# A change to a kernel

A Trainium2 kernel in Tile. Each change is traced through the code before it is run; then its result is given, and at the end why.

## The inputs

From the reference program:

~~~python
D_MODEL = 1024
BATCH = 1
SEQ = 1024
DEPTH = 1
HEAD_DIM = 64
NSA_HEADS = 8
NSA_GROUPS = 2
NSA_REP = NSA_HEADS // NSA_GROUPS
CMP_BLOCK = 32
CMP_STRIDE = 16
CMP_HIDDEN = 256
SEL_BLOCK = 64
SEL_TOPK = 16
NSA_WINDOW = 512
NSA_QBLOCK = 128
SWA_HEADS = 8
SWA_KV_HEADS = 2
SWA_REP = SWA_HEADS // SWA_KV_HEADS
SWA_WINDOW = 128
SWA_QBLOCK = 128
D_FF = 4 * D_MODEL
NUM_BUCKETS = 32
MAX_DISTANCE = 1024
N_BIAS_HEADS = NSA_HEADS + SWA_HEADS
RMS_EPS = 1e-6
NSA_Q_DIM = NSA_HEADS * HEAD_DIM
NSA_KV_DIM = NSA_GROUPS * HEAD_DIM
SWA_Q_DIM = SWA_HEADS * HEAD_DIM
SWA_KV_DIM = SWA_KV_HEADS * HEAD_DIM
IN_SIZES = (NSA_Q_DIM,) + (NSA_KV_DIM,) * 6 + (3 * NSA_HEADS, SWA_Q_DIM, SWA_KV_DIM, SWA_KV_DIM, D_MODEL, D_MODEL)
IN_DIM = int(sum(IN_SIZES))
IN_OFFSETS = tuple(int(o) for o in np.cumsum(IN_SIZES)[:-1])
kernel_name = 'hybrid_nsa_swa_sink_gated_block'
_drawn_inputs = setup_inputs
def setup_inputs(seed: int = 0) -> dict:
    key = jax.random.key(seed)
    ks = jax.random.split(key, 20)
    nrm = lambda k, shape, scale: jax.random.normal(k, shape, jnp.float32) * scale
    gain = lambda k: 1.0 + nrm(k, (DEPTH, D_MODEL), 0.05)
    cin = CMP_BLOCK * HEAD_DIM
    return {
        'x': nrm(ks[0], (BATCH, SEQ, D_MODEL), 1.0),
        'norm_mix_pre': gain(ks[1]),
        'norm_mix_post': gain(ks[2]),
        'norm_mlp_pre': gain(ks[3]),
        'norm_mlp_post': gain(ks[4]),
        'w_in': nrm(ks[5], (DEPTH, D_MODEL, IN_DIM), D_MODEL ** -0.5),
        'cmp_pos_k': nrm(ks[6], (DEPTH, CMP_BLOCK, HEAD_DIM), 0.5),
        'cmp_w1_k': nrm(ks[7], (DEPTH, cin, CMP_HIDDEN), cin ** -0.5),
        'cmp_w2_k': nrm(ks[8], (DEPTH, CMP_HIDDEN, HEAD_DIM), CMP_HIDDEN ** -0.5),
        'cmp_pos_v': nrm(ks[9], (DEPTH, CMP_BLOCK, HEAD_DIM), 0.5),
        'cmp_w1_v': nrm(ks[10], (DEPTH, cin, CMP_HIDDEN), cin ** -0.5),
        'cmp_w2_v': nrm(ks[11], (DEPTH, CMP_HIDDEN, HEAD_DIM), CMP_HIDDEN ** -0.5),
        'attn_sinks': nrm(ks[12], (DEPTH, SWA_HEADS), 0.5),
        'rel_bias': nrm(ks[13], (NUM_BUCKETS, N_BIAS_HEADS), 0.5),
        'w_up_nsa': nrm(ks[14], (DEPTH, NSA_Q_DIM, D_MODEL), NSA_Q_DIM ** -0.5),
        'w_up_swa': nrm(ks[15], (DEPTH, SWA_Q_DIM, D_MODEL), SWA_Q_DIM ** -0.5),
        'w_out': nrm(ks[16], (DEPTH, D_MODEL, D_MODEL), D_MODEL ** -0.5),
        'w_mlp_in': nrm(ks[17], (DEPTH, D_MODEL, D_FF), D_MODEL ** -0.5),
        'w_mlp_out': nrm(ks[18], (DEPTH, D_FF, D_MODEL), D_FF ** -0.5),
    }
def setup_inputs(seed=0):
    import zlib
    import numpy as np
    out = dict(_drawn_inputs(seed))
    spreads = {}
    factors = {'attn_sinks': 8.0}
    for name, (base, spread) in spreads.items():
        noise = np.random.default_rng([zlib.crc32(name.encode()), seed]).standard_normal(out[name].shape)
        drawn = base * np.exp(spread * noise) if base else spread * noise
        out[name] = jnp.asarray(drawn.astype(out[name].dtype))
    for name, factor in factors.items():
        out[name] = (out[name] * factor).astype(out[name].dtype)
    return out
~~~

## The kernel

This version passes the check below. Parts that the changes do not touch are left out, as marked.

~~~python
from contextlib import ExitStack
import concourse.bass as bass
import concourse.tile as tile
from concourse import mybir
from concourse.masks import make_identity
from concourse._compat import with_exitstack
F32 = mybir.dt.float32
F32R = mybir.dt.float32r
AF = mybir.ActivationFunctionType
ALU = mybir.AluOpType
PSUM = bass.MemoryType.PSUM
DRAM = bass.MemoryType.DRAM
P = 128
T = 1024
D = 1024
NB = T // P
HD = 64
FF = 4096
# ... lines 19 to 24 stand in the diff
def tile_hybrid_block(ctx: ExitStack, tc: tile.TileContext, x, norm_mix_pre, norm_mix_post, norm_mlp_pre,
                      norm_mlp_post, w_in, cmp_pos_k, cmp_w1_k, cmp_w2_k, cmp_pos_v, cmp_w1_v, cmp_w2_v,
                      attn_sinks, rel_bias, w_up_nsa, w_up_swa, w_out, w_mlp_in, w_mlp_out, onehot, out):
    nc = tc.nc
    x, out, w_in = x[0], out[0], w_in[0]
    w_up_nsa, w_up_swa, w_out, w_mlp_in, w_mlp_out = (w[0] for w in (w_up_nsa, w_up_swa, w_out, w_mlp_in, w_mlp_out))
    def pool(name, bufs=1, side="left", space=None):
        kw = {} if space is None else {"space": space}
        if space is not DRAM:
            kw["reuse_waits"] = "tile"
        if space is None:
            kw["side"] = side
        return tc.tile_pool(name=name, bufs=bufs, **kw)
    const = ctx.enter_context(pool("const"))
    wp = ctx.enter_context(pool("w"))
    dram = ctx.enter_context(pool("dram", space=DRAM))
    bias_d = dram.tile([16, 1792], F32, name="bias_d")
    rep_d = [dram.tile([8, P, n], F32, name=f"rep{n}_d") for n in (1152, 256, 384)]
    gate_d = dram.tile([2 * D, T], F32, name="gate_d")
    o_d = dram.tile([D, T], F32, name="o_d")
    def load_bcast(dst, vec):
        nc.sync.dma_start(dst, bass.AP(tensor=vec.tensor, offset=vec.offset, ap=[[0, P], [1, vec.shape[-1]]]))
    def split(h, l, src, h_eng="act", l_eng="dve"):
        if h_eng == "act":
            nc.scalar.activation(h, src, AF.Copy)
        else:
            nc.vector.tensor_copy(h, src)
        eng = nc.vector if l_eng == "dve" else nc.gpsimd
        eng.tensor_tensor(l, src, h.bitcast(F32), op=ALU.subtract)
    nw = [0]
    def load_w(parts, shape, hb=3):
        raw = wp.tile([P] + shape, F32, name="wraw", tag="wraw", bufs=2)
        for sl, ap in parts:
            nc.sync.dma_start(raw[sl] if sl is not None else raw, ap)
        h = wp.tile([P] + shape, F32R, name="wh", tag="wh", bufs=hb)
        l = wp.tile([P] + shape, F32R, name="wl", tag="wl", bufs=hb)
        nw[0] += 1
        split(h, l, raw, l_eng="dve" if nw[0] % 2 else "pool")
        return h, l
    def load_wcols(w, c0, n=P, hb=3):
        return load_w([(None, w[:, c0:c0 + n].rearrange("(k p) c -> p k c", p=P))], [w.shape[0] // P, n], hb)
    def mm3(ps, ah, al, bh, bl, first, last):
        nc.tensor.matmul(ps, ah, bh, start=first, stop=False)
        nc.tensor.matmul(ps, ah, bl, start=False, stop=False)
        nc.tensor.matmul(ps, al, bh, start=False, stop=last)
# ... lines 70 to 74 left out
    load_bcast(sink, attn_sinks)
    nsink = const.tile([P, 8], F32, name="nsink")
    nc.vector.tensor_scalar(nsink, sink, -1.0, None, op0=ALU.mult)
    cmask = const.tile([P, 120], F32, name="cmask")
    nc.gpsimd.memset(cmask, 0.0)
    nc.gpsimd.affine_select(cmask, cmask, pattern=[[-16, 120]], compare_op=ALU.is_ge, fill=MASKED,
                            base=56 * 16 - 31, channel_multiplier=1)
    def rstd_of(tp, ss):
        t = tp.tile([P, 1], F32, name="rs_t", tag="rs_t", bufs=3)
        nc.vector.tensor_scalar(t, ss, 1.0 / D, EPS, op0=ALU.mult, op1=ALU.add)
        s = tp.tile([P, 1], F32, name="rs_s", tag="rs_s", bufs=3)
        nc.scalar.activation(s, t, AF.Sqrt)
        r = tp.tile([P, 1], F32, name="rs_r", tag="rs_r", bufs=3)
        nc.vector.reciprocal(r, s)
        a = tp.tile([P, 1], F32, name="rs_a", tag="rs_a", bufs=3)
        nc.vector.scalar_tensor_tensor(a, r, t, r, op0=ALU.mult, op1=ALU.mult)
        nc.vector.tensor_scalar(a, a, -0.5, 1.5, op0=ALU.mult, op1=ALU.add)
        o = tp.tile([P, 1], F32, name="rs_o", tag="rs_o", bufs=3)
        nc.vector.tensor_tensor(o, r, a, op=ALU.mult)
        return o
    def transpose_split(ps_pool, tag, u, th, tl, b0, bufs):
        for k0 in range(0, NB, 4):
            pt = ps_pool.tile([P, 4, P], F32, name="pt", tag=tag, bufs=bufs)
            for j in range(4):
                nc.tensor.transpose(pt[:, j, :], u[:, (k0 + j) * P:(k0 + j + 1) * P], ident)
            split(th[:, k0:k0 + 4, b0:b0 + P], tl[:, k0:k0 + 4, b0:b0 + P], pt)
    def proj(ps_alloc, wh, wl, th, tl, c):
        ps = ps_alloc()
        for k in range(NB):
            mm3(ps, wh[:, k, :], wl[:, k, :], th[:, k, c * 512:(c + 1) * 512], tl[:, k, c * 512:(c + 1) * 512],
                k == 0, k == NB - 1)
        return ps
    with ExitStack() as s_u:
# ... lines 108 to 139 stand in the diff
                nc.sync.dma_start(rb, rel_bias)
# ... lines 141 to 147 stand in the diff
                nc.vector.tensor_copy(strips[:, 1408 + 128:1408 + 256], strips[:, 896:1024])
                nc.gpsimd.dma_start(bias_d, strips)
                src = bias_d[:, :]
                for rep, h0, z0 in zip(rep_d, (0, 0, 8), (0, 1152, 1408)):
                    n = rep.shape[2]
                    nc.gpsimd.dma_start(rep, bass.AP(tensor=src.tensor, offset=src.offset + h0 * 1792 + z0,
# ... lines 154 to 173 stand in the diff
                                dst = xg[par * HD:(par + 1) * HD, g, c * 256:(c + 1) * 256]
                                src = pv4[g * HD:(g + 1) * HD, par, :]
                                if par:
                                    nc.scalar.activation(dst, src, AF.Copy)
                                else:
# ... lines 179 to 196 stand in the diff
                            jj = q4 * 4 + j
                            v, j8 = divmod(jj, 8)
                            ah, al = (t[v].rearrange("p g n j -> p (g n) j")[:, v:v + 127, j8] for t in (xh, xl))
                            mm3(hp[:127, :256], ah, al, w1h[:, j, :], w1l[:, j, :], jj == 0, jj == 15)
                    hs = tp.tile([P, 256], F32, name="hs", tag="hs", bufs=2)
                    nc.vector.tensor_copy(hs[:127, :], hp[:127, :256])
                    g1 = tp.tile([P, 256], F32, name="g1", tag="g1", bufs=2)
                    nc.scalar.activation(g1[:127, :], hs[:127, :], AF.Square)
                    nc.vector.tensor_scalar(g1[:127, :], g1[:127, :], GELU_C * 0.044715, GELU_C, op0=ALU.mult, op1=ALU.add)
                    nc.vector.tensor_tensor(g1[:127, :], g1[:127, :], hs[:127, :], op=ALU.mult)
# ... lines 207 to 225 stand in the diff
                        split(kch, kcl, ps[:, :P].rearrange("p (g n) -> p g n", g=2))
# ... lines 227 to 259 stand in the diff
            ps_s = lambda: pp.tile([P, 512], F32, name="s", tag="s", bufs=3)
            ps_t = lambda: pp.tile([P, 4, P], F32, name="pt", tag="pt", bufs=2)
            ps_o = lambda: pp.tile([P, 512], F32, name="o", tag="o", bufs=1)
            def gate_steps():
                for ch in range(16):
                    wh, wl = load_wcols(w_in, C_GATE + ch * P)
                    for c in range(2):
                        ps = proj(ps_mm, wh, wl, uh, ul, c)
                        g = st.tile([P, 512], F32, name="gst", tag="gst", bufs=2)
                        nc.scalar.activation(g, ps, AF.Copy)
                        nc.gpsimd.dma_start(gate_d[ch * P:(ch + 1) * P, c * 512:(c + 1) * 512], g)
# ... lines 271 to 274 left out
            def fill(amount):
                credit[0] += amount
                while credit[0] >= 1.0:
                    credit[0] -= 1.0
                    next(filler, None)
            def q_proj(qp, c0, tag, bufs):
                wh, wl = load_wcols(w_in, c0)
                qa = qp.tile([P, T], F32R, name="qa", tag=tag, bufs=bufs)
                qb = qp.tile([P, T], F32R, name="qb", tag=tag, bufs=bufs)
                for c in range(2):
                    ps = proj(ps_mm, wh, wl, uh, ul, c)
                    cs = slice(c * 512, (c + 1) * 512)
                    lo, hi = slice(0, HD), slice(HD, P)
                    nc.scalar.activation(qa[lo, cs], ps[lo, :], AF.Copy, scale=0.125)
                    nc.vector.scalar_tensor_tensor(qa[hi, cs], ps[lo, :], 0.125, qa[lo, cs].bitcast(F32),
                                                   op0=ALU.mult, op1=ALU.subtract)
                    nc.scalar.activation(qb[hi, cs], ps[hi, :], AF.Copy, scale=0.125)
                    nc.vector.scalar_tensor_tensor(qb[lo, cs], ps[hi, :], 0.125, qb[hi, cs].bitcast(F32),
                                                   op0=ALU.mult, op1=ALU.subtract)
                return [qa, qb]
            def k_proj(kp, parts, tag, bufs):
                wr = w_in.rearrange("(k p) c -> p k c", p=P)
                wh, wl = load_w([((slice(None), slice(None), slice(a, b)), wr[:, :, c:c + b - a]) for a, b, c in parts],
                                [NB, P])
                res = [(kp.tile([P, T], F32R, name="kh", tag=tag + "h", bufs=bufs),
                        kp.tile([P, T], F32R, name="kl", tag=tag + "l", bufs=bufs)) for _ in range(2)]
                lo, hi = slice(0, HD), slice(HD, P)
                for c in range(2):
                    ps = proj(ps_mm, wh, wl, uh, ul, c)
                    cs = slice(c * 512, (c + 1) * 512)
# ... lines 305 to 310 left out
            def scores(ep, etag, ew, ebufs, qs, qcol, chunks, inits):
# ... lines 312 to 315 left out
                for r in range(4):
                    e = ep.tile([P, ew], F32, name="e", tag=etag, bufs=ebufs)
                    prev, off = inits[r], 0
                    for ci, (kh, kl, w, bias) in enumerate(chunks):
# ... lines 320 to 322 left out
                        if ci == len(chunks) - 1:
                            acc = nm[:, r:r + 1]
                        else:
                            acc = ep.tile([P, 1], F32, name="nm0", tag="nm0", bufs=4)
# ... lines 327 to 330 left out
                    nc.scalar.activation(e[:, :n], e[:, :n], AF.Exp, scale=-1.0, bias=nm[:, r:r + 1],
                                         accum_out=sm[:, r:r + 1])
# ... lines 333 to 337 left out
            def attend(ep, es, off, rows, o, v, first, last):
                pt = ps_t()
                for r in range(4):
                    nc.tensor.transpose(pt[:rows, r, :], es[r][:, off:off + rows], ident)
                th = ep.tile([P, 512], F32R, name="th", tag="th", bufs=2)
                tl = ep.tile([P, 512], F32R, name="tl", tag="tl", bufs=2)
                ptf = pt.rearrange("p a b -> p (a b)")
                split(th[:rows, :], tl[:rows, :], ptf[:rows, :])
                nc.tensor.matmul(o, v, th[:rows, :], start=first, stop=False)
                nc.tensor.matmul(o, v, tl[:rows, :], start=False, stop=last)
            def put_o(o, row0, i):
                oh_ = st.tile([HD, 512], F32, name="osb", tag="osb", bufs=2)
                nc.scalar.activation(oh_, o[HD:P, :], AF.Copy)
                nc.vector.tensor_tensor(oh_, o[0:HD, :], oh_, op=ALU.add)
                nc.gpsimd.dma_start(o_d[row0:row0 + 256, i * P:(i + 1) * P].rearrange("(h d) t -> d h t", d=HD),
                                    oh_.rearrange("d (h t) -> d h t", h=4))
# ... lines 354 to 359 left out
            with ExitStack() as s0:
                qp = s0.enter_context(pool("swa"))
                bsw = qp.tile([P, 8, 256], F32, name="bsw")
                load_strip(bsw, rep_d[2], 0, 256)
                ks = k_proj(qp, [(0, P, C_KB)], "k", 2)
                for g in range(2):
                    qs = q_proj(qp, C_QS + g * 256, "q", 8) + q_proj(qp, C_QS + g * 256 + 128, "q", 8)
                    kh, kl = ks[g]
                    for i in range(NB):
                        k0, y0 = (0, 128) if i == 0 else ((i - 1) * P, 0)
                        n = (i + 1) * P - k0
                        es, nm, sm = scores(
                            qp, "e", 256, 8, qs, slice(i * P, (i + 1) * P),
                            [(kh[:, k0:k0 + n], kl[:, k0:k0 + n], n, lambda r: bsw[:, g * 4 + r, y0:])],
                            [nsink[:, g * 4 + r:g * 4 + r + 1] for r in range(4)])
                        w = qp.tile([P, 4], F32, name="w", tag="wgt", bufs=4)
                        nc.vector.tensor_tensor(w, nm, sink[:, g * 4:g * 4 + 4], op=ALU.add)
                        nc.scalar.activation(w, w, AF.Exp)
                        nc.vector.tensor_tensor(w, w, sm, op=ALU.add)
                        nc.vector.reciprocal(w, w)
                        weigh(es, n, w)
                        o = ps_o()
                        for kb in range(k0 // P, i + 1):
# ... lines 383 to 389 stand in the diff
                for g in range(2):
                    bn = qp.tile([P, 4, T], F32, name="bn", tag="bn", bufs=1)
                    load_strip(bn, rep_d[0], g * 4, T)
                    bfar = qp.tile([P, 4, P], F32, name="bfar", tag="bfar", bufs=1)
                    load_strip(bfar, rep_d[1], g * 4, P)
                    (ksh, ksl), (kwh, kwl) = k_proj(qp, [(0, HD, C_KS + g * HD), (HD, P, C_KW + g * HD)], "k", 2)
                    qs = q_proj(qp, C_QN + g * 256, "q", 4) + q_proj(qp, C_QN + g * 256 + 128, "q", 4)
                    for i in range(NB):
                        qc = slice(i * P, (i + 1) * P)
                        kend = (i + 1) * P
                        y0 = 896 - P * i
                        o = ps_o()
                        ones = [1e30] * 4
                        def weights(sm, br):
# ... lines 404 to 406 left out
                            nc.vector.tensor_tensor(w, w, gsig[:, i, br, g * 4:g * 4 + 4], op=ALU.mult)
# ... lines 408 to 411 left out
                        ec = qp.tile([P, 4, HD], F32, name="ec", tag="ec", bufs=2)
                        for r in range(4):
                            sl = ps[:, r * HD:(r + 1) * HD]
                            nc.tensor.matmul(sl, qs[r][:, qc], kch[:, g, :], start=True, stop=False)
                            nc.tensor.matmul(sl, qs[r][:, qc], kcl[:, g, :], start=False, stop=True)
                        for r in range(4):
                            nc.vector.tensor_tensor_reduce(
                                out=ec[:, r, :], in0=ps[:, r * HD:(r + 1) * HD], in1=cmask[:, 56 - 8 * i:120 - 8 * i],
                                scale=-1.0, scalar=1e20, op0=ALU.add, op1=ALU.min, accum_out=nm[:, r:r + 1])
                        for r in range(4):
                            nc.scalar.activation(ec[:, r, :], ec[:, r, :], AF.Exp, scale=-1.0, bias=nm[:, r:r + 1],
                                                 accum_out=sm[:, r:r + 1])
                        w = weights(sm, 0)
                        nc.vector.tensor_tensor(ec, ec, w[:, :, None].to_broadcast([P, 4, HD]), op=ALU.mult)
                        attend(qp, [ec[:, r, :] for r in range(4)], 0, HD, o,
                               vcc[:, g].rearrange("p a d -> p (a d)"), True, False)
                        if i < 4:
                            chunks = [(kwh[:, 0:kend], kwl[:, 0:kend], kend, lambda r: bn[:, r, y0:])]
# ... lines 430 to 434 left out
                        es, nm, sm = scores(qp, "e", T, 5, qs, qc, chunks, ones)
# ... lines 436 to 438 left out
                                   False, False)
                        chunks = []
                        for c0 in range(0, kend, 512):
                            n = min(512, kend - c0)
                            chunks.append((ksh[:, c0:c0 + n], ksl[:, c0:c0 + n], n,
                                           lambda r, c0=c0, n=n: bn[:, r, y0 + c0:y0 + c0 + n]))
                        es, nm, sm = scores(qp, "e", T, 5, qs, qc, chunks, ones)
                        weigh(es, kend, weights(sm, 1))
                        for kb in range(i + 1):
# ... lines 448 to 480 stand in the diff
                                  w_up_nsa[:, cs].rearrange("(k p) c -> p k c", p=P)),
                                 ((slice(None), slice(4, 8), slice(None)),
# ... lines 483 to 489 stand in the diff
                for c in range(2):
                    ts = slice(c * 512, (c + 1) * 512)
                    t = []
                    for b in (1, 0):
                        ps = ps_any()
                        for k in range(4):
                            kk = b * 4 + k
                            mm3(ps, wh[:, kk, :], wl[:, kk, :], oh_[kk][:, ts], ol_[kk][:, ts], k == 0, k == 3)
                        tt = dp.tile([P, 512], F32, name="tt", tag="tt", bufs=4)
                        nc.vector.tensor_tensor(tt, ps, sig[b][:, ts], op=ALU.mult)
# ... lines 500 to 580 stand in the diff
                if last:
                    ab = acc[:, b, :]
                    sq = ap.tile([P, D], F32, name="sq", tag="sq", bufs=1)
                    ss = ap.tile([P, 1], F32, name="ss3", tag="ss3", bufs=3)
# ... lines 585 to 598 stand in the diff
_OUTS = [((1, 1024, 1024), 'float32')]
def _onehot():
    import numpy as np
    m = np.zeros((32, 1024), np.float32)
    for d in range(1024):
        b = d if d < 16 else 16 + max(k for k in range(16) if d ** 16 >= 64 ** k * 16 ** 16)
        m[b, 1023 - d] = 1.0
    return m
def kernel(**inputs):
# ... lines 608 to 614 left out
    for name in _INS + ['onehot']:
        a = _onehot() if name == 'onehot' else _np.ascontiguousarray(inputs[name])
        arrays[f"in_{name}_dram"] = a
        args.append(nc.dram_tensor(f"in_{name}_dram", a.shape, _mybir.dt.from_np(a.dtype), kind="ExternalInput").ap())
    for i, (shape, dtype) in enumerate(_OUTS):
        dt = _mybir.dt.from_np(_np.dtype(dtype))
        args.append(nc.dram_tensor(f"out_{i}_dram", shape, dt, kind="ExternalOutput").ap())
# ... lines 622 to 626 left out
~~~

## The check

Each version is built for the chip and then run in the instruction-level simulator with its race detector on. The run must end, and the outputs must be finite and agree with the reference within bounds. A version can fail by a data race, a semaphore race, a deadlock, NaN or inf, wrong values, a read of memory that it has not written, or a refusal by the build. The simulator fills memory that was never written with NaN and refuses most reads of bytes that still belong to an earlier tile. Tile gives a tile its slot at its first write; tiles of one tag take their slots in the order in which the code first writes them, while other ready work may be reordered; a deadlock over slots is found when the kernel is built.

## Change 1, to the kernel above

~~~diff
--- before.py
+++ after.py
@@ -19,6 +19,7 @@
 EPS = 1e-6
 MASKED = -1e30
 GELU_C = 0.7978845608028654
+XB = 3
 C_QN, C_KC, C_VC, C_KS, C_VS, C_KW, C_VW, C_G = 0, 512, 640, 768, 896, 1024, 1152, 1280
 C_QS, C_KB, C_VB, C_GATE = 1304, 1816, 1944, 2072
 @with_exitstack
@@ -108,32 +109,37 @@
         up = s_u.enter_context(pool("u", side="right"))
         uh = up.tile([P, NB, T], F32R, name="uh")
         ul = up.tile([P, NB, T], F32R, name="ul")
-        pv = s_u.enter_context(pool("pv"))
+        st = s_u.enter_context(pool("st", side="right"))
+        s_pv = s_u.enter_context(ExitStack())
+        pv = s_pv.enter_context(pool("pv", side="right"))
         vn = pv.tile([P, NB, 4, 2, HD], F32R, name="vn")
         kch = pv.tile([P, 2, HD], F32R, name="kch")
         kcl = pv.tile([P, 2, HD], F32R, name="kcl")
         vcc = pv.tile([HD, 2, 2, HD], F32R, name="vcc")
         gsig = pv.tile([P, NB, 3, 8], F32, name="gsig")
-        st = s_u.enter_context(pool("st"))
-        s_vs = s_u.enter_context(ExitStack())
-        vsp = s_vs.enter_context(pool("vs"))
+        s_vs = s_pv.enter_context(ExitStack())
+        vsp = s_vs.enter_context(pool("vs", side="right"))
         vsw = vsp.tile([P, NB, 2, 2, HD], F32R, name="vsw")
         with ExitStack() as s:
             pp = s.enter_context(pool("ps0", space=PSUM))
-            ps_any = lambda: pp.tile([P, 512], F32, name="ps", tag="ps", bufs=6)
+            ps_mm = lambda: pp.tile([P, 512], F32, name="mm", tag="mm", bufs=2)
+            ps_v = lambda: pp.tile([P, 512], F32, name="v", tag="v", bufs=2)
+            ps_h = lambda: pp.tile([P, 512], F32, name="hid", tag="hid", bufs=2)
+            ps_x = lambda: pp.tile([P, 512], F32, name="px", tag="pt", bufs=2)
             with ExitStack() as s0:
                 tp = s0.enter_context(pool("t0"))
                 gB = tp.tile([P, D], F32, name="gB")
-                load_bcast(gB, norm_mix_pre)
                 for b in range(NB):
                     xt = tp.tile([P, D], F32, name="xt", tag="xt", bufs=4)
                     nc.sync.dma_start(xt, x[b * P:(b + 1) * P, :])
+                    if b == 0:
+                        load_bcast(gB, norm_mix_pre)
                     u = tp.tile([P, D], F32, name="u", tag="u", bufs=3)
                     ss = tp.tile([P, 1], F32, name="ss", tag="ss", bufs=3)
                     nc.scalar.activation(u, xt, AF.Square, accum_out=ss)
                     r = rstd_of(tp, ss)
                     nc.vector.scalar_tensor_tensor(u, xt, r, gB, op0=ALU.mult, op1=ALU.mult)
-                    transpose_split(pp, "ps", u, uh, ul, b * P, 6)
+                    transpose_split(pp, "pt", u, uh, ul, b * P, 2)
                 oh = tp.tile([32, T], F32, name="oh")
                 nc.sync.dma_start(oh, onehot)
                 rb = tp.tile([32, 16], F32, name="rb")
@@ -141,7 +147,7 @@
                 strips = tp.tile([16, 1792], F32, name="strips")
                 nc.gpsimd.memset(strips, MASKED)
                 for c in range(2):
-                    ps = ps_any()
+                    ps = ps_x()
                     nc.tensor.matmul(ps[:16, :], rb, oh[:, c * 512:(c + 1) * 512], start=True, stop=True)
                     nc.vector.tensor_copy(strips[:, c * 512:(c + 1) * 512], ps[:16, :])
                 nc.vector.tensor_copy(strips[:, 1152 + 128:1152 + 255], strips[:, 512:639])
@@ -154,20 +160,22 @@
                                                      ap=[[1792, 8], [0, P], [1, n]]))
             with ExitStack() as s0:
                 tp = s0.enter_context(pool("cmp"))
+                vt = s0.enter_context(pool("v"))
                 zero = tp.tile([P, 256], F32, name="zero")
                 nc.gpsimd.memset(zero, 0.0)
-                for which, (c0, pos, w1, w2) in enumerate(((C_KC, cmp_pos_k, cmp_w1_k, cmp_w2_k),
-                                                           (C_VC, cmp_pos_v, cmp_w1_v, cmp_w2_v))):
+                srcs = ((C_KC, cmp_pos_k, cmp_w1_k, cmp_w2_k), (C_VC, cmp_pos_v, cmp_w1_v, cmp_w2_v))
+                def cmp_in(which):
+                    c0, pos, _, _ = srcs[which]
                     pr = tp.tile([16, P], F32, name="pr", tag="pr", bufs=2)
                     nc.sync.dma_start(pr, pos[0].rearrange("(a b) d -> a (b d)", b=2))
-                    pps = ps_any()
+                    pps = ps_x()
                     nc.tensor.transpose(pps[:, :16], pr, ident[:16, :16])
                     posT = tp.tile([P, 16], F32, name="posT", tag="posT", bufs=2)
                     nc.vector.tensor_copy(posT, pps[:, :16])
                     wh, wl = load_wcols(w_in, c0)
                     xg = tp.tile([P, 2, 512], F32, name="xg", tag="xg", bufs=1)
                     for c in range(2):
-                        ps = proj(ps_any, wh, wl, uh, ul, c)
+                        ps = proj(ps_mm, wh, wl, uh, ul, c)
                         pv4 = ps.rearrange("p (t two) -> p two t", two=2)
                         for g in range(2):
                             for par in range(2):
@@ -179,18 +187,21 @@
                                     nc.vector.tensor_copy(dst, src)
                     xh, xl = [], []
                     for v in range(2):
-                        xa = tp.tile([P, 2, 64, 8], F32, name="xa", tag="xa", bufs=2)
+                        xa = tp.tile([P, 2, 64, 8], F32, name="xa", tag="xa", bufs=1)
                         pb = posT[:, v * 8:(v + 1) * 8]
                         pbb = bass.AP(tensor=pb.tensor, offset=pb.offset, ap=[list(pb.ap[0]), [0, P], [1, 8]])
                         nc.vector.tensor_tensor(xa.rearrange("p g n j -> p (g n) j"),
                                                 xg.rearrange("p g (n j) -> p (g n) j", j=8), pbb, op=ALU.add)
-                        h = tp.tile([P, 2, 64, 8], F32R, name="xh", tag="xh", bufs=2)
-                        l = tp.tile([P, 2, 64, 8], F32R, name="xl", tag="xl", bufs=2)
+                        h = tp.tile([P, 2, 64, 8], F32R, name="xh", tag="xh", bufs=XB)
+                        l = tp.tile([P, 2, 64, 8], F32R, name="xl", tag="xl", bufs=XB)
                         split(h, l, xa)
                         xh.append(h)
                         xl.append(l)
-                    hp = ps_any()
-                    w1r = w1[0].rearrange("(a p) c -> p a c", p=P)
+                    return xh, xl
+                def cmp_hidden(which, xs):
+                    xh, xl = xs
+                    hp = ps_h()
+                    w1r = srcs[which][2][0].rearrange("(a p) c -> p a c", p=P)
                     for q4 in range(4):
                         w1h, w1l = load_w([(None, w1r[:, q4 * 4:(q4 + 1) * 4, :])], [4, 256])
                         for j in range(4):
@@ -207,19 +218,23 @@
                     nc.scalar.activation(g1[:127, :], g1[:127, :], AF.Tanh)
                     nc.vector.tensor_scalar(g1[:127, :], g1[:127, :], 0.5, 0.5, op0=ALU.mult, op1=ALU.add)
                     nc.vector.tensor_tensor(hs[:127, :], hs[:127, :], g1[:127, :], op=ALU.mult)
-                    hth = tp.tile([P, 2, 2, HD], F32R, name="hth", tag="hth", bufs=2)
-                    htl = tp.tile([P, 2, 2, HD], F32R, name="htl", tag="htl", bufs=2)
+                    return hs
+                def cmp_out(which, hs):
+                    w2 = srcs[which][3]
+                    hth = tp.tile([P, 2, 2, HD], F32R, name="hth", tag="hth", bufs=1)
+                    htl = tp.tile([P, 2, 2, HD], F32R, name="htl", tag="htl", bufs=1)
                     nc.vector.tensor_copy(hth, zero.rearrange("p (a b c) -> p a b c", a=2, b=2))
                     nc.vector.tensor_copy(htl, zero.rearrange("p (a b c) -> p a b c", a=2, b=2))
                     for c in range(2):
-                        tps = ps_any()
+                        tps = ps_x()
                         nc.tensor.transpose(tps[:, :127], hs[:127, c * P:(c + 1) * P], ident[:127, :127])
-                        split(hth[:, c, :, :63], htl[:, c, :, :63], tps[:, :P].rearrange("p (g n) -> p g n", g=2)[:, :, :63])
+                        split(hth[:, c, :, :63], htl[:, c, :, :63],
+                              tps[:, :P].rearrange("p (g n) -> p g n", g=2)[:, :, :63])
                     w2r = w2[0].rearrange("(a p) d -> p a d", p=P)
                     if which == 0:
                         w2h, w2l = load_w([((slice(None), slice(None), e), w2r) for e in (slice(0, HD), slice(HD, P))],
                                           [2, P])
-                        ps = ps_any()
+                        ps = ps_h()
                         for c in range(2):
                             mm3(ps[:, :P], w2h[:, c, :], w2l[:, c, :], hth[:, c].rearrange("p g n -> p (g n)"),
                                 htl[:, c].rearrange("p g n -> p (g n)"), c == 0, c == 1)
@@ -227,33 +242,47 @@
                     else:
                         w2h, w2l = load_w([(None, w2r)], [2, HD])
                         for g in range(2):
-                            ps = ps_any()
+                            ps = ps_h()
                             for c in range(2):
                                 mm3(ps[:HD, :HD], hth[:, c, g, :], htl[:, c, g, :], w2h[:, c, :], w2l[:, c, :],
                                     c == 0, c == 1)
                             split(vcc[:, g, 0, :], vcc[:, g, 1, :], ps[:HD, :HD])
-            with ExitStack() as s0:
-                tp = s0.enter_context(pool("v"))
                 NV = 408
-                vh = tp.tile([P, NB, NV], F32R, name="vh")
-                vl = tp.tile([P, NB, NV], F32R, name="vl")
+                vh = vt.tile([P, NB, NV], F32R, name="vh")
+                vl = vt.tile([P, NB, NV], F32R, name="vl")
                 wr = w_in.rearrange("(k p) c -> p k c", p=P)
-                for k2 in range(4):
-                    raw = tp.tile([P, 2, NV], F32, name="vraw", tag="vraw", bufs=2)
-                    ks = slice(2 * k2, 2 * k2 + 2)
-                    nc.sync.dma_start(raw[:, :, 0:128], wr[:, ks, C_VS:C_VS + 128])
-                    nc.sync.dma_start(raw[:, :, 128:280], wr[:, ks, C_VW:C_VW + 152])
-                    nc.sync.dma_start(raw[:, :, 280:408], wr[:, ks, C_VB:C_VB + 128])
-                    split(vh[:, ks, :], vl[:, ks, :], raw)
-                for b in range(NB):
-                    ps = ps_any()
+                def v_weights():
+                    for k in range(NB):
+                        raw = wp.tile([P, NV], F32, name="vraw", tag="wraw", bufs=2)
+                        nc.sync.dma_start(raw[:, 0:128], wr[:, k, C_VS:C_VS + 128])
+                        nc.sync.dma_start(raw[:, 128:280], wr[:, k, C_VW:C_VW + 152])
+                        nc.sync.dma_start(raw[:, 280:408], wr[:, k, C_VB:C_VB + 128])
+                        split(vh[:, k, :], vl[:, k, :], raw, l_eng="pool" if k % 2 else "dve")
+                def v_block(b):
+                    ps = ps_v()
                     bs = slice(b * P, (b + 1) * P)
                     for k in range(NB):
                         mm3(ps[:, :NV], uh[:, k, bs], ul[:, k, bs], vh[:, k, :], vl[:, k, :], k == 0, k == NB - 1)
                     split(vn[:, b, :, 0, :], vn[:, b, :, 1, :], ps[:, 0:256].rearrange("p (a d) -> p a d", a=4))
                     split(vsw[:, b, :, 0, :], vsw[:, b, :, 1, :], ps[:, 280:408].rearrange("p (a d) -> p a d", a=2))
-                    nc.scalar.activation(gsig[:, b].rearrange("p c h -> p h c"),
-                                         ps[:, 256:280].rearrange("p (h c) -> p h c", c=3), AF.Sigmoid)
+                    nc.vector.tensor_copy(gsig[:, b].rearrange("p c h -> p h c"),
+                                          ps[:, 256:280].rearrange("p (h c) -> p h c", c=3))
+                xk = cmp_in(0)
+                xv = cmp_in(1)
+                v_weights()
+                v_block(0)
+                hk = cmp_hidden(0, xk)
+                v_block(1)
+                v_block(2)
+                hv = cmp_hidden(1, xv)
+                v_block(3)
+                v_block(4)
+                cmp_out(0, hk)
+                v_block(5)
+                cmp_out(1, hv)
+                v_block(6)
+                v_block(7)
+                nc.scalar.activation(gsig, gsig, AF.Sigmoid)
         with ExitStack() as s:
             pp = s.enter_context(pool("ps1", space=PSUM))
             ps_mm = lambda: pp.tile([P, 512], F32, name="mm", tag="mm", bufs=2)
@@ -383,7 +412,7 @@
                             attend(qp, es, kb * P - k0, P, o, vsw[:, kb, g].rearrange("p a d -> p (a d)"),
                                    kb == k0 // P, kb == i)
                         put_o(o, 512 + g * 256, i)
-                        fill(0.4)
+                        fill(0.25)
             s_vs.close()
             with ExitStack() as s0:
                 qp = s0.enter_context(pool("nsa"))
@@ -448,33 +477,30 @@
                             attend(qp, es, kb * P, P, o, vn[:, kb, g].rearrange("p a d -> p (a d)"),
                                    False, kb == i)
                         put_o(o, g * 256, i)
-                        fill(0.35 * (i + 1))
+                        fill(22 / 72 * (i + 1))
+            s_pv.close()
+            s_ot = ctx.enter_context(ExitStack())
+            op = s_ot.enter_context(pool("ot"))
+            oh_ = [op.tile([P, T], F32R, name=f"oh{k}") for k in range(8)]
+            ol_ = [op.tile([P, T], F32R, name=f"ol{k}") for k in range(8)]
+            for k in (4, 5, 6, 7, 0, 1, 2, 3):
+                if k < 4 and k % 2 == 0:
+                    fill(3.0)
+                raw = wp.tile([P, T], F32, name="oraw", tag="wraw", bufs=2)
+                nc.sync.dma_start(raw, o_d[k * P:(k + 1) * P, :])
+                split(oh_[k], ol_[k], raw, l_eng="dve" if k % 2 else "pool")
             for _ in filler:
                 pass
     with ExitStack() as s:
+        yp = [s.enter_context(pool("y0", side="right"))]
+        s_y1 = s.enter_context(ExitStack())
+        yp.append(s_y1.enter_context(pool("y1", side="right")))
+        yh = [p.tile([P, NB, 512], F32R, name="yh", tag="yh") for p in yp]
+        yl = [p.tile([P, NB, 512], F32R, name="yl", tag="yl") for p in yp]
         pp = s.enter_context(pool("ps2", space=PSUM))
-        ps_any = lambda: pp.tile([P, 512], F32, name="ps", tag="ps", bufs=8)
-        s_e = s.enter_context(ExitStack())
-        ep = s_e.enter_context(pool("etmp"))
-        gpost = ep.tile([P, D], F32, name="gpost")
-        load_bcast(gpost, norm_mix_post)
-        gpre = ep.tile([P, D], F32, name="gpre")
-        load_bcast(gpre, norm_mlp_pre)
-        s_y1 = s_e.enter_context(ExitStack())
-        y1p = s_y1.enter_context(pool("y1"))
-        s_y0 = s_y1.enter_context(ExitStack())
-        y0p = s_y0.enter_context(pool("y0"))
-        yh = [p.tile([P, NB, 512], F32R, name="yh", tag="yh") for p in (y0p, y1p)]
-        yl = [p.tile([P, NB, 512], F32R, name="yl", tag="yl") for p in (y0p, y1p)]
-        with ExitStack() as s0:
-            op = s0.enter_context(pool("ot", side="right"))
-            dp = s0.enter_context(pool("dtmp"))
-            oh_ = [op.tile([P, T], F32R, name=f"oh{k}") for k in range(8)]
-            ol_ = [op.tile([P, T], F32R, name=f"ol{k}") for k in range(8)]
-            for k in (4, 5, 6, 7, 0, 1, 2, 3):
-                raw = wp.tile([P, T], F32, name="oraw", tag="wraw", bufs=2)
-                nc.sync.dma_start(raw, o_d[k * P:(k + 1) * P, :])
-                split(oh_[k], ol_[k], raw, l_eng="dve" if k % 2 else "pool")
+        ps_any = lambda: pp.tile([P, 512], F32, name="ps", tag="ps", bufs=6)
+        with s_ot:
+            dp = s_ot.enter_context(pool("dtmp"))
             for dc in range(8):
                 cs = slice(dc * P, (dc + 1) * P)
                 wh, wl = load_w([((slice(None), slice(0, 4), slice(None)),
@@ -483,7 +509,7 @@
                                   w_up_swa[:, cs].rearrange("(k p) c -> p k c", p=P))], [8, P])
                 sig = []
                 for b in range(2):
-                    gt = dp.tile([P, T], F32, name="gt", tag="gt", bufs=3)
+                    gt = dp.tile([P, T], F32, name="gt", tag="gt", bufs=4)
                     nc.sync.dma_start(gt, gate_d[b * D + dc * P:b * D + (dc + 1) * P, :])
                     nc.scalar.activation(gt, gt, AF.Sigmoid)
                     sig.append(gt)
@@ -500,81 +526,90 @@
                         t.append(tt)
                     nc.vector.tensor_tensor(t[0], t[0], t[1], op=ALU.add)
                     split(yh[c][:, dc, :], yl[c][:, dc, :], t[0])
-        rp = s.enter_context(pool("res", side="right"))
+        rp = s.enter_context(pool("res"))
         hres = rp.tile([P, NB, D], F32, name="hres")
-        u2h, u2l = [], []
+        u2h = [rp.tile([P, NB, 512], F32R, name="u2h")]
+        u2l = [rp.tile([P, NB, 512], F32R, name="u2l")]
+        s_e = s.enter_context(ExitStack())
+        ep = s_e.enter_context(pool("etmp"))
+        gpost = ep.tile([P, D], F32, name="gpost")
+        load_bcast(gpost, norm_mix_post)
+        gpre = ep.tile([P, D], F32, name="gpre")
+        load_bcast(gpre, norm_mlp_pre)
         wor = w_out.rearrange("(k p) c -> p k c", p=P)
-        for c in range(2):
-            if c == 1:
-                s_y0.close()
-            u2p = s.enter_context(pool(f"u2_{c}", side="right"))
-            u2h.append(u2p.tile([P, NB, 512], F32R, name="u2h"))
-            u2l.append(u2p.tile([P, NB, 512], F32R, name="u2l"))
-            ssp = [ep.tile([P, 2], F32, name="ssp", tag="ssp", bufs=8) for _ in range(4)]
-            for nh in range(2):
-                ns = slice(nh * 512, (nh + 1) * 512)
-                pss = [ps_any() for _ in range(4)]
-                for k2 in range(4):
-                    wh, wl = load_w([(None, wor[:, 2 * k2:2 * k2 + 2, ns])], [2, 512])
-                    for j in range(2):
-                        k = 2 * k2 + j
-                        for t in range(4):
-                            ts = slice(t * P, (t + 1) * P)
-                            mm3(pss[t], yh[c][:, k, ts], yl[c][:, k, ts], wh[:, j, :], wl[:, j, :], k == 0, k == 7)
-                for t in range(4):
-                    b = c * 4 + t
-                    nc.vector.tensor_copy(hres[:, b, ns], pss[t])
-                    junk = ep.tile([P, 512], F32, name="junk", tag="junk", bufs=2)
-                    nc.scalar.activation(junk, pss[t], AF.Square, accum_out=ssp[t][:, nh:nh + 1])
+        ssp = [ep.tile([P, 2], F32, name="ssp", tag="ssp", bufs=8) for _ in range(NB)]
+        def out_proj(c, nh):
+            ns = slice(nh * 512, (nh + 1) * 512)
+            pss = [ps_any() for _ in range(4)]
+            for k2 in range(4):
+                wh, wl = load_w([(None, wor[:, 2 * k2:2 * k2 + 2, ns])], [2, 512])
+                for j in range(2):
+                    k = 2 * k2 + j
+                    for t in range(4):
+                        ts = slice(t * P, (t + 1) * P)
+                        mm3(pss[t], yh[c][:, k, ts], yl[c][:, k, ts], wh[:, j, :], wl[:, j, :], k == 0, k == 7)
             for t in range(4):
                 b = c * 4 + t
-                ss = ep.tile([P, 1], F32, name="ss", tag="ss", bufs=3)
-                nc.vector.tensor_tensor(ss, ssp[t][:, 0:1], ssp[t][:, 1:2], op=ALU.add)
-                r = rstd_of(ep, ss)
-                xt = ep.tile([P, D], F32, name="xt", tag="xt", bufs=2)
-                nc.sync.dma_start(xt, x[b * P:(b + 1) * P, :])
-                hb = hres[:, b, :]
-                nc.vector.scalar_tensor_tensor(hb, hb, r, gpost, op0=ALU.mult, op1=ALU.mult)
-                nc.vector.tensor_tensor(hb, hb, xt, op=ALU.add)
-                ss2 = ep.tile([P, 1], F32, name="ss2", tag="ss2", bufs=3)
-                nc.scalar.activation(xt, hb, AF.Square, accum_out=ss2)
-                r2 = rstd_of(ep, ss2)
-                u2 = ep.tile([P, D], F32, name="u2", tag="u2", bufs=1)
-                nc.vector.scalar_tensor_tensor(u2, hb, r2, gpre, op0=ALU.mult, op1=ALU.mult)
-                transpose_split(pp, "ps", u2, u2h[c], u2l[c], t * P, 8)
+                nc.scalar.activation(hres[:, b, ns], pss[t], AF.Copy)
+                junk = ep.tile([P, 512], F32, name="junk", tag="junk", bufs=1)
+                nc.scalar.activation(junk, pss[t], AF.Square, accum_out=ssp[b][:, nh:nh + 1])
+        def norm_blk(b):
+            ss = ep.tile([P, 1], F32, name="ss", tag="ss", bufs=3)
+            nc.vector.tensor_tensor(ss, ssp[b][:, 0:1], ssp[b][:, 1:2], op=ALU.add)
+            r = rstd_of(ep, ss)
+            xt = ep.tile([P, D], F32, name="xt", tag="xt", bufs=2)
+            nc.sync.dma_start(xt, x[b * P:(b + 1) * P, :])
+            hb = hres[:, b, :]
+            nc.vector.scalar_tensor_tensor(hb, hb, r, gpost, op0=ALU.mult, op1=ALU.mult)
+            nc.gpsimd.tensor_tensor(hb, hb, xt, op=ALU.add)
+            ss2 = ep.tile([P, 1], F32, name="ss2", tag="ss2", bufs=3)
+            nc.scalar.activation(xt, hb, AF.Square, accum_out=ss2)
+            r2 = rstd_of(ep, ss2)
+            nc.vector.scalar_tensor_tensor(xt, hb, r2, gpre, op0=ALU.mult, op1=ALU.mult)
+            transpose_split(pp, "pt", xt, u2h[b // 4], u2l[b // 4], (b % 4) * P, 2)
+        out_proj(0, 0)
+        out_proj(0, 1)
+        norm_blk(0)
+        out_proj(1, 0)
+        norm_blk(1)
+        norm_blk(2)
+        out_proj(1, 1)
+        norm_blk(3)
         s_y1.close()
-        s_e.close()
-        ap = s.enter_context(pool("acc"))
-        acc = ap.tile([P, NB, D], F32, name="acc")
-        G = 2
-        NG = FF // P // G
-        gB = ap.tile([P, D], F32, name="gB2")
-        def mlp1(gi):
-            res = []
-            for j in range(G):
-                wh, wl = load_wcols(w_mlp_in, (gi * G + j) * P)
-                fh = ap.tile([P, T], F32R, name="fh", tag="fh", bufs=3)
-                fl = ap.tile([P, T], F32R, name="fl", tag="fl", bufs=3)
-                for c in range(2):
-                    ps = proj(ps_any, wh, wl, u2h[c], u2l[c], 0)
-                    cs = slice(c * 512, (c + 1) * 512)
-                    r = ap.tile([P, 512], F32, name="r", tag="r", bufs=2)
-                    nc.scalar.activation(r, ps, AF.Relu)
-                    nc.vector.tensor_tensor(r, r, r, op=ALU.mult)
-                    split(fh[:, cs], fl[:, cs], r)
-                res.append((fh, fl))
-            return res
-        def mlp2(gi, f):
-            ws = [load_w([(None, w_mlp_out[(gi * G + j) * P:(gi * G + j + 1) * P, :])], [D]) for j in range(G)]
-            last = gi == NG - 1
+        u2h.append(yp[0].tile([P, NB, 512], F32R, name="u2h1", tag="yh"))
+        u2l.append(yp[0].tile([P, NB, 512], F32R, name="u2l1", tag="yl"))
+        fp = s.enter_context(pool("f", side="right"))
+        NF = FF // P
+        def mlp1_w(ch):
+            wh, wl = load_wcols(w_mlp_in, ch * P)
+            fh = fp.tile([P, T], F32R, name="fh", tag="fh", bufs=4)
+            fl = fp.tile([P, T], F32R, name="fl", tag="fl", bufs=4)
+            return wh, wl, fh, fl
+        def mlp1_half(wf, c):
+            wh, wl, fh, fl = wf
+            ps = proj(ps_any, wh, wl, u2h[c], u2l[c], 0)
+            cs = slice(c * 512, (c + 1) * 512)
+            r = fp.tile([P, 512], F32, name="r", tag="r", bufs=2)
+            nc.scalar.activation(r, ps, AF.Relu)
+            nc.vector.tensor_tensor(r, r, r, op=ALU.mult)
+            split(fh[:, cs], fl[:, cs], r)
+        def mlp1(ch):
+            wf = mlp1_w(ch)
+            for c in range(2):
+                mlp1_half(wf, c)
+            return wf[2:]
+        def mlp2(c0, n, fs):
+            f = fs[c0:c0 + n]
+            ws = [load_w([(None, w_mlp_out[(c0 + j) * P:(c0 + j + 1) * P, :])], [D]) for j in range(n)]
+            last = c0 + n == NF
             for b in range(NB):
                 bs = slice(b * P, (b + 1) * P)
                 for nh in range(2):
                     ns = slice(nh * 512, (nh + 1) * 512)
                     ps = ps_any()
-                    for j in range(G):
-                        mm3(ps, f[j][0][:, bs], f[j][1][:, bs], ws[j][0][:, ns], ws[j][1][:, ns], j == 0, j == G - 1)
-                    if gi == 0:
+                    for j in range(n):
+                        mm3(ps, f[j][0][:, bs], f[j][1][:, bs], ws[j][0][:, ns], ws[j][1][:, ns], j == 0, j == n - 1)
+                    if c0 == 0:
                         nc.scalar.activation(acc[:, b, ns], ps, AF.Copy)
                     else:
                         nc.vector.tensor_tensor(acc[:, b, ns], ps, acc[:, b, ns], op=ALU.add)
@@ -585,14 +620,29 @@
                     nc.scalar.activation(sq, ab, AF.Square, accum_out=ss)
                     r = rstd_of(ap, ss)
                     nc.vector.scalar_tensor_tensor(ab, ab, r, gB, op0=ALU.mult, op1=ALU.mult)
-                    nc.vector.tensor_tensor(ab, ab, hres[:, b, :], op=ALU.add)
+                    eng = nc.vector if b == NB - 1 else nc.gpsimd
+                    eng.tensor_tensor(ab, ab, hres[:, b, :], op=ALU.add)
                     nc.sync.dma_start(out[bs, :], ab)
-        f = mlp1(0)
+        wf = []
+        for ch in range(3):
+            wf.append(mlp1_w(ch))
+            mlp1_half(wf[ch], 0)
+            norm_blk(4 + ch)
+        norm_blk(7)
+        for ch in range(3):
+            mlp1_half(wf[ch], 1)
+        s_e.close()
+        ap = s.enter_context(pool("acc"))
+        acc = ap.tile([P, NB, D], F32, name="acc")
+        gB = ap.tile([P, D], F32, name="gB2")
         load_bcast(gB, norm_mlp_post)
-        for gi in range(NG):
-            nf = mlp1(gi + 1) if gi + 1 < NG else None
-            mlp2(gi, f)
-            f = nf
+        fs = [w[2:] for w in wf] + [mlp1(3)]
+        c0 = 0
+        for n in [2] * 14 + [1, 3]:
+            mlp2(c0, n, fs)
+            c0 += n
+            while len(fs) < min(NF, c0 + 4):
+                fs.append(mlp1(len(fs)))
 _INS = ['x', 'norm_mix_pre', 'norm_mix_post', 'norm_mlp_pre', 'norm_mlp_post', 'w_in', 'cmp_pos_k', 'cmp_w1_k',
         'cmp_w2_k', 'cmp_pos_v', 'cmp_w1_v', 'cmp_w2_v', 'attn_sinks', 'rel_bias', 'w_up_nsa', 'w_up_swa', 'w_out',
         'w_mlp_in', 'w_mlp_out']
~~~

### Trace

1. Hunks in order.
- H1: constant `XB = 3`.
- H2: pools `st`, `pv`, `vs` move to the right side; PSUM pool `ps0` goes from tag `ps` (6) to tags `mm`, `v`, `hid`, `pt` (2 each); the `gB` load moves into `b == 0`.
- H3: strips matmul uses `ps_x` (tag `pt`).
- H4 to H7: the compress loop becomes `cmp_in`, `cmp_hidden`, `cmp_out`; `xa` bufs 1, `xh`/`xl` bufs `XB`, `hth`/`htl` bufs 1; pool `v` opens beside `cmp`; `vraw` joins tag `wraw`; `gsig` is copied raw and gets one Sigmoid at the end; a new call order.
- H8: `fill(0.25)`.
- H9: `fill(22 / 72 * (i + 1))`; pool `ot` and the `o_d` loads move up; `y0`, `y1` go right; `ps2` tag `ps` bufs 6.
- H10: `gt` bufs 4.
- H11, H12: `out_proj`, `norm_blk`, `mlp1_w`, `mlp1_half`, `mlp2(c0, n, fs)`; `u2h1`/`u2l1` reuse tags `yh`/`yl`; tag `pt` in `ps2`; `fh`/`fl` bufs 4; GpSimd adds.

2. H2, PSUM space. `ps0`: four tags of 2 slots, each [128,512] or [128,4,128] fp32 = 2048 B = one bank, 8 banks of 8. `ps2`: 6 + 2 = 8. Both fit exactly. `gB` is loaded at `b == 0` ahead of its first read in `scalar_tensor_tensor(u, xt, r, gB, ...)`.

3. H4 to H7, tags `xh`/`xl`, 3 slots. `cmp_in(0)` writes xh#0, xh#1; `cmp_in(1)` writes xh#2, xh#3. Does xh#3 get a slot? It needs xh#0 released. The readers of xh#0 are the `mm3(hp[:127, :256], ah, al, ...)` of `cmp_hidden(0)` with `v, j8 = divmod(jj, 8)` giving v = 0, so jj 0 to 7, q4 = 0 and 1. These stand later in the code than `split(h, l, xa)` of xh#3. Tile may move other ready work ahead, so this is a deadlock only if those matmuls depend on xh#3.

4. What those matmuls need. Tag `wh`/`wl` (3 slots): #0 from `cmp_in(0)`, #1 from `cmp_in(1)`, #2 and #3 for q4 = 0, 1. #3 needs #0 released, whose readers are `proj(ps_mm, ...)` of `cmp_in(0)`, long finished. Tag `wraw` (2 slots): two from `cmp_in`, eight `vraw`, then the w1 tiles; each `vraw` is released by `split(vh[:, k, :], vl[:, k, :], raw, ...)`, which needs only `vh`, `vl`. Tag `hid`: `hp` is its first tile. Tag `xa` (1 slot): xa#3 is the last of its tag, so nothing waits behind it; `xg` and `posT` likewise. No chain leads back to xh#3, so the cycle is absent: q4 = 0, 1 run, xh#0 is freed, xh#3 is written, `cmp_hidden(1)` follows. Tag `hid` then runs hp0, hp1, one tile in `cmp_out(0)`, two in `cmp_out(1)`, each released by its copy or split.

5. SBUF in that phase, bytes per partition. Pool `w`: wraw 2×4096, wh and wl 3×4096 each = 32768. `u` 65536. `st`: gst 4096, osb 4096 = 8192. `pv`: vn 16384, kch and kcl 1024, vcc 1024, gsig 768 = 19200. `vs` 8192. Subtotal 133888. `cmp`: zero 1024, pr 1024, posT 128, xg 4096, xa 4096, xh 12288, xl 12288, hs 2048, g1 2048, hth and htl 2048 = 41088. `v`: 2×8×408×4 = 26112. Total 201088, plus `const` (cmask 480, nsink 32, ident and sink in lines left out). The Trainium skill, SBUF — State Buffer, gives about 208 KiB usable = 212992. The margin is over 10 KiB; with `XB` = 4 it would shrink by 8192.

6. `gsig`: all eight `v_block(b)` write [b] whole (24 columns from `ps[:, 256:280]`), then the Sigmoid runs once over the tile; values are unchanged. `vraw` is 1632 B, inside the `wraw` slot.

7. H8, H9, the filler. 32 steps if it yields once per half (the yield is in lines left out). Credits: 16×0.25 = 4, 2×36×22/72 = 22, 2×3.0 = 6, total 32; `for _ in filler` drains any remainder. A gate step spans wh across interleaved `load_w` calls: a paused step holds one of three `wh` slots. Tags order first writes only, and the paused half needs an `mm` slot whose first write follows the `q_proj`/`k_proj` tiles. Between SWA groups credit is 2, a whole channel; after SWA 4. After NSA g = 0 the count is near 15 (14 or 15 by rounding), so a channel may be half done while `k_proj` and two `q_proj` take three `wh` tiles: held slot A, k in B, q1 in C, q2 back in a freed slot once k's `proj` ends. That works if a slot comes from the free pool; with strict rotation q2 would need A. The old count there was floor(6.4 + 12.6), 19 or 18 by rounding, so it settles nothing; the free-pool allocation is what closes it. Space at `ot`: 32768 + 65536 + 8192 + 65536, ample.

8. H11, out phase space. `w` 32768, y0 and y1 65536, `res` 32768 + 32768, `etmp`: gains 8192, xt 8192, junk 2048, small tiles about 1 to 2 KiB. About 184 KiB, fits. After `s_y1.close()` pool `f` is 16384×2 + 4096 = 36864 against 32768 freed: about 188 KiB. MLP phase: 32768 + 32768 (y0) + 36864 + 65536 + acc 32768 + gB 4096 + sq 4096 = 208896; the remainder to 212992 is 4096. It must hold `const` (ident 512 at 128 fp32, cmask 480, sink and nsink 64, about 1056) and six small tags of 3 slots (576 B at 32 B each). Sum about 210530, under the limit by about 2.4 KiB. The old version held 32768 + 98304 (hres, two u2) + acc pool (32768 + 4096 + 24576 + 4096 + 4096) = 200704, so growth is 8192. The exact limit and `const` are not printed.

9. `u2h1` with tag `yh` in `yp[0]`, default bufs 1: its first write in `norm_blk(4)` follows the last read of `yh[0]` in `out_proj(0, 1)`. `norm_blk(4..7)` read `ssp[b]` after `out_proj(1, 1)`. `xt` is overwritten by Square, then by the normed value, after the GpSimd add read it; all GpSimd operands are SBUF. Both ScalarE reads of `pss[t]` share one engine.

10. Early MLP. ch 0, 1, 2 hold all three `wh` slots until `mlp1_half(wf[ch], 1)`, which needs only `norm_blk(4..7)`; those load no weights. Then `mlp1(3)` takes wh#3, and fh holds 4. `mlp2(0, 2)` frees f0, f1; `mlp1(4)`, `mlp1(5)` follow. After the 14th trip c0 = 28, len(fs) = 32. n = 1: c0 = 29. n = 3: three `ws` fill three `wh` slots, earlier ones released; `last` = 29 + 3 == 32. Every ff chunk is summed once, and `c0 == 0` seeds `acc`.

11. Weighing. No fault is certain. The riskiest access is the write of xh#3 with 3 slots, closed by `divmod(jj, 8)`: xh#0 is freed after q4 = 1 without any dependence on xh#3. Next come the thin SBUF margin of step 8 (a refusal) and the paused gate step of step 7. The forecast is a pass.

Verdict before the run: it passes the check (chance of passing: 62 in 100).

### Result

The version passed the check.

## Why change 1 passed

A near version deadlocked:

~~~text
DeadlockException: Deadlock detected!
Tile wh_9060 (needed by I-9062, InstActivation from kernel.py::50) is waiting for a slot of tag 'wh' (without tag= or offset=, a tile's tag is its name) of pool 'w' (bufs=3); all of that tag's slots are held by wh_8811, wh_8894, wh_8977.
Tile wraw_9274 (needed by I-9275, InstDMACopy from kernel.py::59) is waiting for a slot of tag 'wraw' (without tag= or offset=, a tile's tag is its name) of pool 'w' (bufs=2); all of that tag's slots are held by wraw_9058, wraw_9268.
If the tiles on a line above must be live at the same time, raise bufs= for their tag or give some of them another tag.
  line 673, in kernel: with _tile.TileContext(nc) as tc:
~~~

From that version to this one (the hunks that bear on the fault; 3 others are left out):

~~~diff
--- before.py
+++ after.py
@@ -629,9 +625,10 @@
                     nc.sync.dma_start(out[bs, :], ab)
         wf = []
-        for ch in range(4):
+        for ch in range(3):
             wf.append(mlp1_w(ch))
             mlp1_half(wf[ch], 0)
             norm_blk(4 + ch)
-        for ch in range(4):
+        norm_blk(7)
+        for ch in range(3):
             mlp1_half(wf[ch], 1)
         s_e.close()
@@ -640,9 +637,11 @@
         gB = ap.tile([P, D], F32, name="gB2")
         load_bcast(gB, norm_mlp_post)
-        fs = [[w[2:] for w in wf[2 * g:2 * g + 2]] for g in range(2)]
-        for gi in range(NG - 2):
-            mlp2(gi, fs[gi])
-            fs.append(mlp1(gi + 2))
-        mlp2(NG - 2, fs[NG - 2] + fs[NG - 1])
+        fs = [w[2:] for w in wf] + [mlp1(3)]
+        c0 = 0
+        for n in [2] * 14 + [1, 3]:
+            mlp2(c0, n, fs)
+            c0 += n
+            while len(fs) < min(NF, c0 + 4):
+                fs.append(mlp1(len(fs)))
 _INS = ['x', 'norm_mix_pre', 'norm_mix_post', 'norm_mlp_pre', 'norm_mlp_post', 'w_in', 'cmp_pos_k', 'cmp_w1_k',
         'cmp_w2_k', 'cmp_pos_v', 'cmp_w1_v', 'cmp_w2_v', 'attn_sinks', 'rel_bias', 'w_up_nsa', 'w_up_swa', 'w_out',
~~~

The tightest place is tag `wh`, which `load_w` gives three slots (`hb=3`). In the early MLP each `mlp1_w(ch)` keeps its `wh` tile until `mlp1_half(wf[ch], 1)`. `for ch in range(3):` with a separate `norm_blk(7)` holds exactly three, and `mlp1(3)` stands after the second halves in the code.

The near version ran `for ch in range(4):`. The fourth `wh` needs a release, which needs a second half. By the Tile rule stated with the check, tiles of one tag are first written in code order, so that half's `ps` tile comes after the `ps` tile of `mlp1_half(wf[3], 0)`, which needs the fourth `wh`. That is the cycle.

The message fits: `wh_9060` waits on `wh_8811`, `wh_8894`, `wh_8977`, ids 83 apart; one trip of that loop as printed here makes 83 tiles and instructions (8 in `mlp1_w`, 30 in `mlp1_half`, 45 in `norm_blk`), which matches channels 0 to 3. The `wraw` line is a consequence: `wraw_9058` likely feeds the blocked split. `wraw_9268` and `wraw_9274`, 6 apart, are likely the first `mlp2` loads.

The near version's `mlp2(NG - 2, fs[NG - 2] + fs[NG - 1])` would also need four `wh` tiles live in every accumulation group if its `mlp2`, which is not printed, loads all its weights first as this one does (not run alone). `[2] * 14 + [1, 3]` caps that at three. The build found the deadlock, so no program existed; the simulator pass settles nothing about the chip.

The trace in hindsight. The forecast was right. Step 10 decided it: three `wh` tiles in three slots, in the early loop and at n = 3. One phrase there is false: "needs only `norm_blk(4..7)`". The second half also needs `ps` and `r` tiles in tag order, and the `ps` order closes the near version's cycle; here the earlier tiles of those tags need no fourth `wh`. Step 11 ranked xh#3 riskiest and left `wh` of step 10 unranked. Steps 5, 7 and 8 rested on left-out lines (`const`, the yield, the starting credit), and step 8 guessed `ident`. Step 8's "About 184 KiB" and "about 188 KiB" are false: the listed tiles sum to 182272 bytes plus the small tiles, about 180 KiB, and about 184 KiB once pool `f` replaces `y1`; both still fit. The result settles that `XB = 3`, the new `fill` amounts and the MLP phase (estimated at 210528 bytes) all build.

To carry over. When a Tile change splits one tile's readers into an early and a late part, or widens a group that reads several weight tiles at once, count the tiles of that tag live together against `bufs`. Then check whether the releasing reader writes a tile of another tag that stands in code order behind work needing the blocked tile.
